# Transformer block with linear attention, delta rule, Fourier and convolution mixers

A Trainium2 kernel in Tile, and a series of changes to it. Each change is traced through the code, then its result is given.

The kernel first records every operation in a `Program`, with the views it reads and writes, then replays the chosen order under `tc.manual_schedule()`. Weights arrive as 282 chunks of eight 128x128 blocks; each chunk is loaded into a `wraw` buffer and split into `wh` and `wl`, and `mm3` issues three matmuls per product to recover precision. PSUM is handed out as whole banks, four of kind `st` and four of kind `sd`, while other temporaries share SBUF slots assigned by `place`. TensorE does the matmuls and transposes, ScalarE the activations and copies, VectorE the elementwise work, and the sync queue the transfers. `op` derives predecessors from overlapping reads and writes and treats all columns of a PSUM bank as one unit.

## The inputs

The reference program's inputs, by name, type and shape:

~~~text
x: float32 [1, 256, 1024]
mem: float32 [1, 256, 1024]
norm_w: float32 [1, 1024]
w_in: float32 [1, 1024, 6160]
gla_w_gate_up: float32 [1, 16, 512]
gla_b_gate: float32 [1, 512]
gla_norm_w: float32 [1, 256]
hgrn_lower_bounds: float32 [1, 512]
hgrn_norm_w: float32 [1, 128]
mem_norm_w: float32 [1, 1024]
w_mem_kv: float32 [1, 1024, 1024]
xattn_norm_w: float32 [1, 128]
w_out: float32 [1, 2048, 1024]
final_norm_w: float32 [1024]
meta_tokens_2: float32 [16, 1024]
norm_gains_2: float32 [1, 6, 1024]
ffn1_wi_2: float32 [1, 1024, 5632]
ffn1_wo_2: float32 [1, 2816, 1024]
ffn2_wi_2: float32 [1, 1024, 5632]
ffn2_wo_2: float32 [1, 2816, 1024]
w_in_2: float32 [1, 1024, 7184]
sconv_w_2: float32 [1, 3, 512]
dn_conv_w_2: float32 [1, 3, 1536]
dn_A_log_2: float32 [1, 2, 4]
dn_dt_bias_2: float32 [1, 2, 4]
dn_norm_2: float32 [1, 128]
w_fourier_2: float32 [1, 512, 1024]
w_sconv_out_2: float32 [1, 512, 1024]
w_dn_out_2: float32 [1, 512, 1024]
w_out_2: float32 [1, 1024, 1024]
~~~

## The kernel

This version passes the check below. Parts that the changes do not touch are left out, as marked.

~~~python
from contextlib import ExitStack
import numpy as np
import concourse.bass as bass
import concourse.tile as tile
from concourse import mybir
from concourse._compat import with_exitstack
F32 = mybir.dt.float32
F32R = mybir.dt.float32r
I32 = mybir.dt.int32
AF = mybir.ActivationFunctionType
ALU = mybir.AluOpType
AX = mybir.AxisListType
MUL, ADD, SUB = ALU.mult, ALU.add, ALU.subtract
P = 128
T1 = 256
NMETA = 16
T2 = T1 + NMETA
KD = 8
KF = 22
TPC = 8
NTILES = 2256
NCH = NTILES // TPC
EPS = 1e-6
HSCALE = 128.0 ** -0.5
LB_FLOOR = 1e-30
PV = {}
# ... lines 27 to 34 left out
NPV = _n
CM_NAMES = ["eye", "ones"] + [f"f{i}" for i in range(1, 6)] + ["ui", "li", "su", "sl"] + [
    f"b{i}" for i in range(1, 6)] + ["d16"]
CM = {n: i for i, n in enumerate(CM_NAMES)}
class Buf:
    n = 0
    def __init__(self, shape, dtype, kind):
        self.shape, self.dtype, self.kind = tuple(shape), dtype, kind
        self.cols = int(np.prod(shape[1:]))
        self.at = None
        Buf.n += 1
        self.id = Buf.n
        self.first = self.last = self.opener = self.pe = None
        self.wl, self.rl = [], []
    def ap(self):
        if self.at is None:
            self.at = self.make()
        a = self.at
        if len(self.shape) > 2:
            names = "abcd"[:len(self.shape) - 1]
            kw = {c: d for c, d in zip(names, self.shape[1:])}
            a = a.rearrange(f"p ({' '.join(names)}) -> p {' '.join(names)}", **kw)
        return a if self.shape[0] == P else a[0:self.shape[0]]
class View:
    def __init__(self, buf, p0, ix, chain, dtype):
        self.buf, self.p0, self.np_, self.ix, self.chain, self.dtype = buf, p0[0], p0[1], ix, chain, dtype
        self._m = None
    @property
    def shape(self):
        return (self.np_,) + self.ix.shape
    def _new(self, ix, step, p=None, dtype=None):
        return View(self.buf, p or (self.p0, self.np_), ix, self.chain + (step,), dtype or self.dtype)
    def __getitem__(self, key):
        key = key if isinstance(key, tuple) else (key,)
        a, b, _ = key[0].indices(self.np_)
        return self._new(self.ix[key[1:]], ("get", key), (self.p0 + a, b - a))
    def rearrange(self, pat, **kw):
        def parse(t):
            out, cur = [], None
            for w in t.replace("(", " ( ").replace(")", " ) ").split():
                if w == "(":
                    cur = []
                elif w == ")":
                    out.append(cur)
                    cur = None
                elif cur is None:
                    out.append([w])
                else:
                    cur.append(w)
            return out[1:]
        lhs, rhs = (parse(t) for t in pat.split("->"))
        size = dict(kw)
        for grp, d in zip(lhs, self.ix.shape):
            known = int(np.prod([size[c] for c in grp if c in size]))
            for c in grp:
                if c not in size:
                    size[c] = d // known
        names = [c for g in lhs for c in g]
        x = self.ix.reshape([size[c] for c in names])
        x = x.transpose([names.index(c) for g in rhs for c in g])
        x = x.reshape([int(np.prod([size[c] for c in g])) for g in rhs])
        return self._new(x, ("rearrange", pat, kw))
    def unsqueeze(self, ax):
        return self._new(np.expand_dims(self.ix, ax - 1), ("unsqueeze", ax))
    def to_broadcast(self, shape):
        return self._new(np.broadcast_to(self.ix, shape[1:]), ("to_broadcast", list(shape)))
    def bitcast(self, dt):
        return self._new(self.ix, ("bitcast", dt), dtype=dt)
    @property
    def mask(self):
        if self._m is None:
            b = np.zeros(self.buf.cols, np.uint8)
            b[self.ix.ravel()] = 1
            self._m = int.from_bytes(np.packbits(b).tobytes(), "big")
        return self._m
    def ap(self):
        a = self.buf.ap()
        for st in self.chain:
            if st[0] == "get":
                a = a[st[1]]
            elif st[0] == "rearrange":
                a = a.rearrange(st[1], **st[2])
            else:
                a = getattr(a, st[0])(st[1])
        return a
class KTiles:
    def __init__(self, tiles):
        self.tiles = tiles
    def __getitem__(self, key):
        if isinstance(key[1], int):
            return self.tiles[key[1]][(key[0],) + tuple(key[2:])]
        return KTiles([t[(key[0],) + tuple(key[2:])] for t in self.tiles[key[1]]])
def real(x):
    return x.ap() if isinstance(x, View) else x
class Op:
    light = False
class Program:
    LAT = {"pe": 200, "act": 145, "dve": 130, "sp": 0}
    SWITCH = 1300
    WINDOW = 800
    def __init__(self, slots):
        self.slots = slots
        self.ops = []
        self.bufs = []
        self.opened = {}
        self.bias = 0
        self.lead = False
    def buf(self, shape, dtype, kind=None, name=""):
        b = Buf(shape, dtype, kind)
        b.name = name
        self.bufs.append(b)
        return View(b, (0, shape[0]), np.arange(b.cols).reshape(shape[1:]), (), dtype)
    def op(self, eng, fn, reads, writes, dur, tset=None, behind=(), after=()):
        o = Op()
        o.eng, o.fn, o.dur, o.lat, o.tset = eng, fn, dur, self.LAT[eng], tset
        o.prio = len(self.ops) + self.bias
        o.lead = self.lead
        if eng != "pe" and any(isinstance(v, View) and v.buf.kind == "st" for v in reads):
            o.prio -= EVB
        o.opens, o.bufs = [], []
        preds = {b: 0 for b in behind}
        preds.update((b, 1) for b in after)
        touch = [(v, False) for v in reads if isinstance(v, View)] + [(v, True) for v in writes if isinstance(v, View)]
        for v, wr in touch:
            b = v.buf
            if b not in o.bufs:
                o.bufs.append(b)
                if b.opener is None:
                    assert wr, "read before it is written"
                    b.opener = o
                    if b.kind is not None:
                        o.opens.append(b)
                        seen = self.opened.setdefault(b.kind, [])
                        n = AHEAD.get(b.kind, 1)
                        for p in seen[-n - 2:len(seen) - n + 1]:
                            if p is not o:
                                preds.setdefault(p, 0)
                        seen.append(o)
                elif b.opener is not o:
                    preds.setdefault(b.opener, 0)
            p0, p1, m = v.p0, v.p0 + v.np_, v.mask
            if b.kind in ("st", "sd"):
                m = -1
            for lst in ((b.wl, b.rl) if wr else (b.wl,)):
# ... lines 179 to 298 left out
    CLASSES = (16, 64, 272, 544, 1088)
    def place(self, slack=400):
        def width(b):
            return min((c for c in self.CLASSES if c >= b.cols), default=b.cols)
        slots = []
        for b in sorted((b for b in self.bufs if b.kind is None and b.first is not None),
                        key=lambda b: (-width(b), b.first)):
            fit = None
            for n, (w, used) in enumerate(slots):
                gap = min((b.first - l if l <= b.first else f - b.last for f, l in used), default=0)
                if all(l + slack <= b.first or b.last + slack <= f for f, l in used):
                    if fit is None or (w, -gap) < fit[:2]:
                        fit = (w, -gap, n)
            if fit is None:
                slots.append((width(b), []))
                fit = (0, 0, len(slots) - 1)
            slots[fit[2]][1].append((b.first, b.last))
            b.slot = f"slot{fit[2]}"
        return sum(w for w, _ in slots)
WARM = 10
GAP = 8
GAP2 = 10
LEAD = 1000
MIX = (4, 5, 6, 7, 0)
MIXK = ("st",) * 4 + ("sd",) * 2
MIXR = ((1, 2), (3, 8), (9, 10), (11,))
AHEAD = {"sd": 2, "st": 1}
NLEAD = 1
SL = True
R2 = True
RF = True
NDH, NCQ = 2, 2
GA = True
XA = False
CUT = 0
LCUT = 1
EVB = 700
GKK = ("st", "sd", "sd", "sd")
N0 = 3
NL = (0, 0, 0)
CONV_LEAD = 500
CAPS = {"wraw": 4, "wh": 5, "wl": 5, "st": 4, "sd": 4}
SET_LNEXP = "natural_log_exp_and_others"
SET_SILU = "silu_and_others"
TC_KW = {}
TSET = {AF.Exp: SET_LNEXP, AF.Ln: SET_LNEXP, AF.Silu: SET_SILU, AF.Tanh: SET_SILU}
def _n(ap):
    r = 1
    for d in ap.shape[1:]:
        r *= int(d)
    return r
@with_exitstack
def kernel_body(ctx: ExitStack, tc: tile.TileContext, xT, memT, metaT, ws, pvd, wupd, cmd, dftd,
                      out, order, dbg=None):
    nc = tc.nc
    V, S, TE = nc.vector, nc.scalar, nc.tensor
    sbp = ctx.enter_context(tc.tile_pool(name="sb", bufs=1))
    psp = ctx.enter_context(tc.tile_pool(name="ps", bufs=1, space=bass.MemoryType.PSUM))
    drp = ctx.enter_context(tc.tile_pool(name="dr", bufs=1, space=bass.MemoryType.DRAM))
    WT = {"wraw": F32, "wh": F32R, "wl": F32R}
    slots = {}
    for k, n in CAPS.items():
        slots[k] = [sbp.tile([P, TPC * P], WT[k], name=f"{k}{i}", tag=f"{k}{i}") if k in WT else
                    psp.tile([P, 512], F32, name=f"{k}{i}", tag=f"{k}{i}") for i in range(n)]
    pr = Program(slots)
    def sb(shape, name, dt=F32, kind=None):
        return pr.buf(shape, dt, kind, name)
    def sbk(K, T, name, dt=F32):
        pairs = [sb([P, 2, T], name, dt) for _ in range(K // 2)]
        r = KTiles([pairs[k // 2][:, k % 2] for k in range(K)])
        r.pairs = pairs
        return r
    def bank(kind="sd"):
        return pr.buf([P, 512], F32, kind)
    def is_ap(x):
        return not isinstance(x, (int, float))
    def in_ps(*aps):
        return any(is_ap(a) and a.buf.kind in ("st", "sd") for a in aps)
    def emit(eng, call, reads, writes, dur, tset=None, behind=(), after=(), **kw):
        def fn():
            call(**{k: real(v) for k, v in kw.items() if v is not None})
        return pr.op(eng, fn, reads, writes, dur, tset, behind, after)
    def act(out, in_, func, scale=1.0, bias=0.0, accum=None, behind=()):
        dur = (51 if in_ps(in_) else 93) + 0.8334 * _n(in_) + 93 * (is_ap(scale) + is_ap(bias))
        return emit("act", S.activation, [in_, scale, bias], [out, accum], dur, TSET.get(func), behind,
                    out=out, in_=in_, func=func, bias=bias, scale=scale, accum_out=accum)
    def cpy(out, in_):
        return emit("act", S.copy, [in_], [out], (51 if in_ps(in_) else 93) + 0.8334 * _n(in_), out=out, in_=in_)
    def tt(out, a, b, op, behind=()):
        return emit("dve", V.tensor_tensor, [a, b], [out], 69 + _n(out) / 0.96, None, behind, out=out, in0=a, in1=b, op=op)
    def stt(out, a, s, b, op0, op1):
        return emit("dve", V.scalar_tensor_tensor, [a, s, b], [out], 69 + _n(out) / 0.96 + 61 * is_ap(s),
                    out=out, in0=a, scalar=s, in1=b, op0=op0, op1=op1)
    def ts(out, a, s1, op0, s2=None, op1=None):
        def fn():
            kw = {} if op1 is None else {"op1": op1}
            V.tensor_scalar(out=real(out), in0=real(a), scalar1=real(s1), scalar2=real(s2), op0=op0, **kw)
        return pr.op("dve", fn, [a, s1, s2], [out], 69 + _n(out) / (0.96 if in_ps(a) else 1.92) + 61 * is_ap(s1))
    def vcpy(out, in_):
        return emit("dve", V.tensor_copy, [in_], [out], 69 + _n(out) / (0.96 if in_ps(in_) else 1.92),
                    out=out, in_=in_)
    def recip(out, in_):
        return emit("dve", V.reciprocal, [in_], [out], 69 + 6.3 * _n(out), out=out, in_=in_)
    def reduce(out, in_, op):
        return emit("dve", V.tensor_reduce, [in_], [out], 69 + _n(in_) / 0.96, out=out, in_=in_, axis=AX.X, op=op)
    def pick(out, mask, data):
        return emit("dve", V.copy_predicated, [mask, data, out], [out], 69 + _n(out) / 0.96,
                    out=out, mask=mask, data=data)
    def mset(out, v):
        return emit("dve", V.memset, [], [out], 69 + _n(out) / 0.96, ap=out, constant=v)
    def dma(out, in_, behind=(), after=(), rate=360.0):
        n = _n(out) * int(out.shape[0]) * 4
        return emit("sp", nc.sync.dma_start, [in_], [out], n / rate, None, behind, after, out=out, in_=in_)
    def mm(ps, lhsT, rhs, start=True, stop=True, behind=()):
        o = emit("pe", TE.matmul, [lhsT, rhs], [ps], 4 * max(_n(rhs) / 2.4, _n(lhsT) / 2.4, 25) + 3,
                 None, behind, out=ps, lhsT=lhsT, rhs=rhs, start=start, stop=stop)
        o.light = False
        return o
    def mm3(ps, groups, start, stop):
        def fn():
            o = real(ps)
            for i, (a, b) in enumerate(groups):
                TE.matmul(o, real(a), real(b), start=start and i == 0, stop=stop and i == len(groups) - 1)
        return pr.op("pe", fn, [x for g in groups for x in g], [ps], len(groups) * (_n(ps) / 2.4 + 2.6))
    def mms(prods):
        def fn():
            for ps, a, b in prods:
                TE.matmul(real(ps), real(a), real(b), start=True, stop=True)
        dur = sum(4 * max(_n(b) / 2.4, _n(a) / 2.4) + 4 for _, a, b in prods)
        o = pr.op("pe", fn, [x for _, a, b in prods for x in (a, b)], [p[0] for p in prods], dur)
        o.light = True
        return o
    def tpose(ps, in_, ident):
        return emit("pe", TE.transpose, [in_, ident], [ps], max(100, _n(ps)) + 8, out=ps, in_=in_, identity=ident)
    stream = {"raw": {}, "n": 0}
    def load(c):
        while stream["n"] <= c:
            raw = sb([P, TPC * P], "wraw", F32, "wraw")
            n = 2 if stream["n"] < NDH else 1
            for i in range(n):
                sl = slice(i * TPC * P // n, (i + 1) * TPC * P // n)
                dma(raw[:, sl], ws[stream["n"]][:, sl])
            stream["raw"][stream["n"]] = raw
            stream["n"] += 1
    def take(name, k, m, n_=1):
        c, o = divmod(len(order), TPC)
        assert o + n_ <= TPC
        if o == 0:
            load(c)
            raw = stream["raw"].pop(c)
            h = stream["h"] = sb([P, TPC * P], "wh", F32R, "wh")
            l = stream["l"] = sb([P, TPC * P], "wl", F32R, "wl")
            n = 4 if c < NCQ else 2
            was, pr.bias = pr.bias, -CONV_LEAD
            for i in range(n):
                sl = slice(i * TPC * P // n, (i + 1) * TPC * P // n)
                cpy(h[:, sl], raw[:, sl])
                tt(l[:, sl], raw[:, sl], h[:, sl].bitcast(F32), SUB)
            pr.bias = was
        for i in range(n_):
            order.append((name, k, m + i))
        return stream["h"][:, o * P:(o + n_) * P], stream["l"][:, o * P:(o + n_) * P]
    pv = sb([P, NPV], "pv")
    xr = sbk(KD, T1, "xr")
    mr = sbk(KD, T1, "mr")
    dma(pv, pvd)
    def pc(name, i=0):
        o, w = PV[name]
        return pv[:, o + i:o + i + 1]
    wu = sb([P, P], "wu")
    mset(wu, 1.0)
# ... lines 470 to 474 left out
    def warm(n, behind=()):
        ps = bank()[:, 0:P]
        for i in range(n):
            mm(ps, wu, wu, behind=behind)
    warm(WARM)
    def silu(out, in_):
        silus.append(act(out, in_, AF.Silu, behind=lnexps))
    def preload(tset):
        pr.op("act", lambda: None, [], [], 0, tset, [silus[-1]])
    def split(H, L, src):
        cpy(H, src)
        tt(L, src, H.bitcast(F32), SUB)
    def split_scaled(H, L, src, col, behind=()):
        act(H, src, AF.Copy, scale=col, behind=behind)
        stt(L, src, col, H.bitcast(F32), MUL, SUB)
    def group(nms, K, xH, xL, T, kinds=(), t0s=None):
        pss = [bank(k) for k in kinds or ["st"] * len(nms)]
        t0s = t0s or [0] * len(nms)
        for k in range(K):
            for ps, (name, m), t in zip(pss, nms, t0s):
                wH, wL = take(name, k, m)
                h, l = xH[:, k, t:], xL[:, k, t:]
                mm3(ps[:, :T - t], [(wL, h), (wH, h), (wH, l)], k == 0, k == K - 1)
        return [ps[:, :T - t] for ps, t in zip(pss, t0s)]
    def groupA(name, ms, K, xH, xL, T):
        return group([(name, m) for m in ms], K, xH, xL, T)
    def groupB(name, nb, K, xH, xL, ntt=2):
        pss = [bank("st") for _ in range(ntt)]
        for k in range(K):
            wH, wL = take(name, k, nb * 4, 4)
            for t, ps in enumerate(pss):
                a, b = xH[:, k, t * P:(t + 1) * P], xL[:, k, t * P:(t + 1) * P]
                mm3(ps, [(a, wL), (a, wH), (b, wH)], k == 0, k == K - 1)
        return pss
    class SumSq:
        def __init__(self, T, name, nlate=2):
            self.T, self.name, self.acc, self.n, self.late = T, name, None, 0, []
            self.first_late = KD - nlate
        def add(self, src, scale=1.0, lead=False):
            q = sb([P, self.T], self.name + "_q")
            self.n += 1
            if self.n > self.first_late:
                pr.bias, pr.lead = -LEAD, lead
            act(q, src, AF.Square, scale=scale)
            pr.bias, pr.lead = 0, False
            if self.n > self.first_late:
                self.late.append(q)
            elif self.acc is None:
                self.acc = q
            else:
                tt(self.acc, self.acc, q, ADD)
        def total(self):
            ps = bank()[:, :self.T]
            mm(ps, cmv("ones"), self.acc, True, not self.late)
            pr.bias = -LEAD
            for q in self.late:
                self.end = mm(ps, cmv("ones"), q, False, q is self.late[-1])
            pr.bias = 0
            return ps
    def cuts(T, n):
        return [slice(i * T // n, (i + 1) * T // n) for i in range(n)]
    def rsqrt_le(out, ps, D, lbias=0.0, eps=None, lead=False):
        was, pr.bias, pr.lead = pr.bias, -LEAD if lead else 0, lead
        sls = cuts(_n(out), LCUT if lead else 1)
        for sl in sls:
            act(out[:, sl], ps[:, sl], AF.Ln, scale=1.0 / D, bias=c_eps if eps is None else eps)
        for sl in sls:
            o = act(out[:, sl], out[:, sl], AF.Exp, scale=-0.5, bias=lbias)
        pr.bias, pr.lead = was, False
        return o
    def log_sigmoid(out, x, tmp):
        act(tmp, x, AF.Abs)
        act(tmp, tmp, AF.Exp, scale=-1.0)
        act(tmp, tmp, AF.Ln, bias=c_one)
        stt(out, x, 0.0, tmp, ALU.min, SUB)
    def sigmoid(out, x, tmp):
        log_sigmoid(out, x, tmp)
        act(out, out, AF.Exp)
    xH, xL = sbk(KD, T1, "xH", F32R), sbk(KD, T1, "xL", F32R)
    for k in range(0, KD, 2):
        dma(xr.pairs[k // 2], xT[:, k:k + 2])
        load(k // 2)
    for k in range(KD):
        split_scaled(xH[:, k], xL[:, k], xr[:, k], pc("norm", k))
    cm = sb([P, len(CM_NAMES), P], "cm")
    def cmv(n):
        return cm[:, CM[n]]
    wup = sb([16, 512], "wup")
    def token_stats(src, name, behind=()):
        acc2 = None
        for pair in src.pairs:
# ... lines 566 to 569 left out
            else:
                tt(acc2, acc2, sq, ADD)
        acc = sb([P, T1], name + "_acc")
        tt(acc, acc2[:, 0], acc2[:, 1], ADD)
        ps = bank()
        mm(ps[:, :T1], cmv("ones"), acc)
        r = sb([P, T1], name + "_r")
        rsqrt_le(r, ps[:, :T1], 1024)
        ps2 = bank()
        for t in range(2):
            mm(ps2[:, t:t + 1], acc[:, t * P:(t + 1) * P], cmv("ones")[:, 0:1])
        rc = sb([P, 2], name + "_rc")
        rsqrt_le(rc, ps2[:, 0:2], 1024)
# ... lines 583 to 612 left out
    def linear_scores(a, qq, k, name):
# ... lines 614 to 618 left out
        def half(x, b, n):
            return x.rearrange("p u (n two b) -> p u n two b", two=2, b=b)[:, :, :, n]
        def queries(x, b):
            return x.rearrange("p t h (n two b) -> p (t h) n two b", two=2, b=b)[:, :, :, 1]
# ... lines 623 to 636 left out
        for lev in range(1, 9):
            b = 1 << (lev - 1)
            def part(x, n):
                return x.rearrange("p u (n two) -> p u n two", two=2)[:, :, :, n:n + 1]
            n = P // (2 * b)
# ... lines 642 to 685 left out
    def head_norm(pss, pt, cols, D, idx, both=None):
# ... lines 687 to 691 left out
        H, L = sb([P, T1], "hn_H", F32R), sb([P, T1], "hn_L", F32R)
# ... lines 693 to 714 left out
    def rounds(gens, width):
        live, gens = [], list(gens)
        while live or gens:
            if gens and len(live) < width:
                live.append(gens.pop(0))
            live = [g for g in live if next(g, live) is None]
# ... lines 721 to 764 left out
    def parts3(a, b):
        return [(a[1], b[0]), (a[0], b[0]), (a[0], b[1])]
    def pair(shape, name):
        return sb(shape, name + "H", F32R), sb(shape, name + "L", F32R)
# ... lines 769 to 875 left out
    def ffn(wi, wo, aH, aL, T, r, hid_cb):
# ... lines 877 to 892 left out
        for m in range(KD):
            (ps,) = groupA(wo, [m], KF, fH, fL, T)
            hid_cb(m, ps)
    y1 = sbk(KD, T2, "y1")
    sq1 = SumSq(T2, "sq1")
    def ffn1_out(m, ps):
        sq1.add(ps, lead=SL)
        act(y1[:, m], ps, AF.Copy, scale=hg[:, m:m + 1])
    ffn("ffn1_wi", "ffn1_wo", hH, hL, T2, rn, ffn1_out)
    ry = sb([P, T2], "ry")
    rsqrt_le(ry, sq1.total(), 1024, lead=True)
    warm(GAP, [sq1.end])
    h1 = sbk(KD, T2, "h1")
    nH, nL = sbk(KD, T2, "nH", F32R), sbk(KD, T2, "nL", F32R)
    sq2 = SumSq(T2, "sq2", NL[1])
    for k in range(KD):
        pr.bias, pr.lead = -LEAD if k < 4 else 0, k < NLEAD
        for c in cuts(T2, 2 if k < CUT else 1):
            tt(y1[:, k, c], y1[:, k, c], ry[:, c], MUL)
            tt(h1[:, k, c], y1[:, k, c], h0[:, k, c], ADD)
            split_scaled(nH[:, k, c], nL[:, k, c], h1[:, k, c], pv[:, g_o + 16 + k:g_o + 17 + k])
        pr.bias, pr.lead = 0, False
        sq2.add(h1[:, k])
    r2 = sb([P, T2], "r2")
    rsqrt_le(r2, sq2.total(), 1024, lead=R2)
    dma(cm[:, 7:17], cmd[:, 7:17], hold)
    bd = sb([P, 256], "bd")
    tm = sb([P, 4, T2 // 2], "tm")
    dma(bd, dftd[:, 0:256], hold)
    dma(tm, dftd[:, 256:256 + 4 * (T2 // 2)].rearrange("p (c t) -> p c t", c=4), hold)
    TQ = NMETA - 2
    CH = [(0, 16), (16, 128), (144, 128)]
    qkv_ps = {}
    first = MIX
    qt0 = [TQ if m < 4 else 0 for m in range(12)]
    ps, *pss = group([("dn_logit", 0)] + [("qkv", m) for m in first], KD, nH, nL, T2, MIXK,
                     [0] + [qt0[m] for m in first])
    qkv_ps.update(zip(first, pss))
    lg = sb([16, T2], "lg")
    tt(lg, ps[0:16], r2[0:16], MUL)
    lt = sb([P, 3, 16], "lt")
    mset(lt, 0.0)
    ps = bank()
    for c, (t0, n) in enumerate(CH):
        tpose(ps[0:n, c * 16:(c + 1) * 16], lg[:, t0:t0 + n], cmv("eye")[0:16, 0:16])
        vcpy(lt[0:n, c], ps[0:n, c * 16:(c + 1) * 16])
    beta = sb([P, 3, 8], "beta")
    btmp = sb([P, 3, 8], "btmp")
    sigmoid(beta, lt[:, :, 0:8], btmp)
    gdec = sb([P, 3, 8], "gdec")
    gx = sb([P, 3, 8], "gx")
    tt(gx, lt[:, :, 8:16], pv[:, do:do + 8].unsqueeze(1).to_broadcast([P, 3, 8]), ADD)
    act(gdec, gx, AF.Abs)
    act(gdec, gdec, AF.Exp, scale=-1.0)
    act(gdec, gdec, AF.Ln, bias=c_one)
    stt(gdec, gx, 0.0, gdec, ALU.max, ADD)
    tt(gdec, gdec, ea.unsqueeze(1).to_broadcast([P, 3, 8]), MUL)
    ts(gdec, gdec, -1.0, MUL)
    gdH, gdL = sb([P, 3, 8], "gdH", F32R), sb([P, 3, 8], "gdL", F32R)
    split(gdH, gdL, gdec)
    cmr = sb([P, 2, P], "cmr", F32R)
    cpy(cmr, cm[:, CM["su"]:CM["sl"] + 1])
    CMR = {"su": 0, "sl": 1}
    def pad_tile(name, t0=0):
        u = sb([P, T2 + 2], name)
        if t0 == 0:
            mset(u[:, 0:1], 0.0)
        mset(u[:, T2 + 1:T2 + 2], 0.0)
        return u
# ... lines 962 to 964 left out
    def conv3(dst, u, wcol, t0=0):
        act(dst, u[:, t0 + 1:T2 + 1], AF.Copy, scale=wcol(1))
        stt(dst, u[:, t0:T2], wcol(0), dst, MUL, ADD)
        stt(dst, u[:, t0 + 2:T2 + 2], wcol(2), dst, MUL, ADD)
    for ms in (first,) + MIXR:
        if ms[0] not in qkv_ps:
            qkv_ps.update(zip(ms, group([("qkv", m) for m in ms], KD, nH, nL, T2, (), [qt0[m] for m in ms])))
        for m in ms:
            part, h = divmod(m, 4)
            dst, ps, t0 = (qT, kT, vt)[part], qkv_ps[m], qt0[m]
            u = pad_tile("upad", t0)
            tt(u[:, t0 + 1:T2 + 1], ps, r2[:, t0:], MUL)
            t0 = NMETA if t0 else 0
            c = sb([P, T2], "cv")[:, t0:]
            conv3(c, u, lambda j: pc("dnconv", j * 12 + m), t0)
            if part == 2:
                act(dst[:, h], c, AF.Silu)
            else:
                act(c, c, AF.Silu)
                q = sb([P, T2], "cq")[:, t0:]
                act(q, c, AF.Square)
                pt = bank()[:, t0:T2]
                mm(pt, cmv("ones"), q)
                rsqrt_le(q, pt, 1.0, lbias=c_lhs if part == 0 else 0.0)
                tt(dst[:, h, t0:], c, q, MUL)
    ktok = [sb([P, 4, P], "ktok") for _ in range(3)]
    vtok = [sb([P, 4, P], "vtok") for _ in range(3)]
    for src, dst in ((kT, ktok), (vt, vtok)):
        for c, (t0, n) in enumerate(CH):
            ps = bank()
            for h in range(4):
                tpose(ps[0:n, h * P:(h + 1) * P], src[:, h, t0:t0 + n], cmv("eye"))
            cpy(dst[c][0:n].rearrange("p h d -> p (h d)"), ps[0:n])
    def ecols(c0, c1):
        n, m = CH[c0][1], c1 - c0
        e = sb([P, 5, m, 8], f"ecol{c0}")
        ps = bank()[:, 0:40 * m].rearrange("p (a c b) -> p a c b", c=m, b=8)
        for i, nm in enumerate(("ui", "li", "sl", "su")):
            mm(ps[0:n, i], cmv(nm)[0:n, 0:n], gdec[0:n, c0:c1])
        mm(ps[:, 4], cmv("ones")[0:n], gdec[0:n, c0:c1])
        act(e[0:n, 0:4], ps[0:n, 0:4], AF.Exp)
        act(e[:, 4], ps[:, 4], AF.Exp)
        return [e[:, :, c] for c in range(m)]
    ec = ecols(0, 1) + ecols(1, 3)
    def decay_maps(d, c, want_e):
# ... lines 1010 to 1012 left out
        for g in (gdH, gdL):
            G = sb([P, 4, P], "Gd", F32R)[0:n, :, 0:n]
# ... lines 1015 to 1037 left out
    def systems(c, dirs):
        t0, n = CH[c]
        N, AT = {}, {}
# ... lines 1041 to 1047 left out
        QD = {}
# ... lines 1049 to 1058 left out
    def level(N, W, X, n, d, lev, last=False):
# ... lines 1060 to 1063 left out
        Y = sb([P, 4, P], "Yi")[0:n, :, 0:n]
# ... lines 1065 to 1069 left out
        def half(x, i):
            return x.rearrange("p h (n two b) -> p h n two b", two=2, b=b)[:, :, :, i]
# ... lines 1072 to 1081 left out
    def parts(N, W, X, d, b, last):
# ... lines 1083 to 1085 left out
        def cut(t, r, c, h):
            return t[r[0]:r[1], h, c[0]:c[1]]
        def mat():
            return bank().rearrange("p (h i) -> p h i", h=4)
        ps = mat()
        mms([(cut(ps, y, x, h), cut(N, x, y, h), cut(X, x, x, h)) for x, y in fs for h in range(4)])
        Y = sb([P, 4, P], "Yi")
# ... lines 1093 to 1106 left out
    def inverse_small(key, N, n, d, nlev):
        W = sb([P, 4, P], "Wi")[0:n, :, 0:n]
        X = sb([P, 4, P], "Xi")[0:n, :, 0:n]
# ... lines 1110 to 1120 left out
    B = 16
    big = [(0, 1), (0, 2), (1, 1), (1, 2)]
    HS = 8 * (B * P + B)
    nd = [drp.tile([1, 4 * HS], F32, name=f"nd{i}", tag=f"nd{i}") for i in range(4)]
    xd = [drp.tile([P, B * B], F32, name=f"xd{i}", tag=f"xd{i}") for i in range(2)]
# ... lines 1126 to 1130 left out
    for c in range(3):
        N, AT, QD = systems(c, (0,) if c == 0 else (0, 1))
        for d in N:
            if c == 0:
                small = inverse_small((d, c), N[d], CH[c][1], d, 4)
            else:
# ... lines 1137 to 1140 left out
                src = flat.rearrange("(s x) -> s x", s=32)[:, 0:B * P].rearrange("s (j k) -> s j k", k=P)[:, :, 0:B]
                dma((Dt, Lt)[d][i * 32:(i + 1) * 32], src, after=[w], rate=60.0)
            dn_in[d, c] = (AT.get(d), QD[d])
    for _ in small:
# ... lines 1145 to 1150 left out
    for j in range(B - 1):
        n, m = B - 1 - j, j + 1
        pd = sb([P, 64], "pd")[:, 0:n * m].rearrange("p (r c) -> p r c", c=m)
        tt(pd, Lt[:, m:, j:j + 1].to_broadcast([P, n, m]), Rt[:, j:j + 1, 0:m].to_broadcast([P, n, m]), MUL)
        tt(Rt[:, m:, 0:m], Rt[:, m:, 0:m], pd, SUB)
    vcpy(Tt, Rt.rearrange("p r c -> p c r"))
    comp = []
    for i, (a, b) in enumerate(((Tt, Rt), (Rt, Tt))):
        ws_ = [dma(xd[i][sl], x[sl].rearrange("p r c -> p (r c)")) for sl, x in ((slice(0, 64), a), (slice(64, P), b))]
        t = sb([P, 16, B], "comp")
        dma(t, xd[i].rearrange("s x -> (s x)").rearrange("(g p i) -> p g i", g=16, i=B), after=ws_, rate=60.0)
        comp.append(t)
    uf = sb([P, 4, T2], "uf")
    HT = T2 // 2
    uo = sb([P, 4, HT], "uo")
    um = sb([P, 4, 2, P], "um")
    ur = sb([P, 4, P], "ur")[0:32 + HT - P - 1]
    for f0 in range(0, 4, 2):
        for i, ps in enumerate(groupA("u_f", [f0, f0 + 1], KD, nH, nL, T2)):
            tt(uf[:, f0 + i], ps, r2, MUL)
        lo, hi_ = uf[:, f0:f0 + 2, 1:HT], uf[:, f0:f0 + 2, HT + 1:T2][:, :, ::-1]
        tt(uo[:, f0:f0 + 2, 0:HT - 1], lo, hi_, SUB)
        tt(lo, lo, hi_, ADD)
        ps = bank().rearrange("p (f a x) -> p f a x", f=2, a=2)
        for i in range(2):
            mm(ps[:, i, 0], uf[:, f0 + i, 0:P], bd[:, 0:P])
            mm(ps[:, i, 1], uo[:, f0 + i, 0:P], bd[:, P:256])
        cpy(um[:, f0:f0 + 2], ps)
    ps = bank().rearrange("p (f x) -> p f x", f=4)
    for f in range(4):
        mm(ps[0:32, f], uf[:, f, P:P + 32], bd[:, 0:P])
        mm(ps[32:32 + HT - P - 1, f], uo[:, f, P:HT - 1], bd[:, P:256])
    cpy(ur, ps[0:32 + HT - P - 1])
    yH, yL = sb([P, 4, T1], "yH", F32R), sb([P, 4, T1], "yL", F32R)
    yf = sb([P, 4, T1], "yf")
    nl = HT + 1 - NMETA
    for f in range(4):
        ps = bank()[:, 0:2 * HT].rearrange("p (a o) -> p a o", a=2)
        mm(ps[:, 0], um[:, f, 0], tm[:, 0], True, False)
        mm(ps[:, 0], ur[:, f], tm[0:32 + HT - P - 1, 2], False, True)
        mm(ps[:, 1], um[:, f, 1], tm[:, 1], True, False)
        mm(ps[:, 1], ur[:, f], tm[0:32 + HT - P - 1, 3], False, True)
        sn = sb([P, HT], "sn")
        cpy(sn, ps[:, 1])
        tt(yf[:, f, 0:nl], ps[:, 0, NMETA - 1:], sn[:, NMETA - 1:], ADD)
        tt(yf[:, f, nl:], ps[:, 0, 0:HT - 1][:, ::-1], sn[:, 0:HT - 1][:, ::-1], SUB)
        split(yH[:, f], yL[:, f], yf[:, f])
    def inverse(key):
        d, c = key
        i = big.index(key)
        WX = []
        for t in comp:
            x = sb([P, 4, P], "Wi")
            if XA and t is comp[1]:
                for j in range(8):
                    act(x[:, :, j * B:(j + 1) * B], t[:, 4 * i:4 * i + 4], AF.Copy, scale=cmv("d16")[:, j * B:j * B + 1])
            else:
                tt(x.rearrange("p h (b i) -> p h b i", i=B),
                   t[:, 4 * i:4 * i + 4].unsqueeze(2).to_broadcast([P, 4, 8, B]),
                   cmv("d16").rearrange("p (b i) -> p b i", i=B).unsqueeze(1).to_broadcast([P, 4, 8, B]), MUL)
            WX.append(x)
        W, X = WX
        inv[key] = W
        yield from level(Ns[key], W, X, P, d, 5)
        yield from parts(Ns[key], W, X, d, 32, False)
        yield from parts(Ns[key], W, X, d, 64, True)
    work += [inverse(k) for k in big]
    while work:
        work = [w for w in work if next(w, work) is None]
    for kk_, v in dn_in.items():
        dn_in[kk_] = (inv[kk_],) + v
    def dn_chunk(d, c, Sin, want_state):
        t0, n = CH[c]
        W, AT, QD = dn_in[d, c]
        if Sin is None:
            R = vtok[c][0:n]
        else:
# ... lines 1228 to 1230 left out
            R = sb([P, 4, P], "Rr")
            neg = sb([P, 4], "neg")
            ts(neg, ec[c][:, d, d * 4:d * 4 + 4], -1.0, MUL)
            for h in range(4):
                stt(R[:, h], ps[:, h * P:(h + 1) * P], neg[:, h:h + 1], vtok[c][:, h], MUL, ADD)
        ps = bank()
        for h in range(4):
# ... lines 1238 to 1268 left out
    for h0_ in range(0, 4, 2):
        for i, ps in enumerate(groupA("z", [h0_, h0_ + 1], KD, nH[:, :, NMETA:], nL[:, :, NMETA:], T1)):
            h = h0_ + i
            tt(zs[:, h], ps, r2[:, NMETA:], MUL)
            act(zs[:, h], zs[:, h], AF.Silu)
    dn_gens = []
    def dn_head(h):
        b = bank()
        for c in (1, 2):
            n = len(terms[c])
            for i, (x, y) in enumerate(terms[c]):
                mm(b[:, (c - 1) * P:c * P], x[:, h], y[:, h], i == 0, i == n - 1)
        yield
        yield from head_norm([b[:, :T1]], b[:, T1:], [pc("dn_norm")], 128, h)
        tt(on[h], on[h], zs[:, h], MUL)
        split(dH[:, h], dL[:, h], on[h])
    for h in range(4):
        dn_gens.append(dn_head(h))
    rounds(dn_gens, 3)
    cH, cL = sb([P, 4, T1], "cH", F32R), sb([P, 4, T1], "cL", F32R)
    for j in range(4):
        pb_, pc_, ph_ = groupA("u_sc", [j, 4 + j, 8 + j], KD, nH[:, :, TQ:], nL[:, :, TQ:], T2 - TQ)
        u = pad_tile("upad", TQ)
        t = sb([P, T2], "sct")[:, TQ:]
        bt = sb([P, T1], "scb")
        tt(t, pc_, r2[:, TQ:], MUL)
        tt(u[:, TQ + 1:T2 + 1], ph_, r2[:, TQ:], MUL)
        tt(bt, pb_[:, NMETA - TQ:], r2[:, NMETA:], MUL)
        tt(u[:, TQ + 1:T2 + 1], u[:, TQ + 1:T2 + 1], t, MUL)
        c = sb([P, T1], "cv")
        conv3(c, u, lambda i: pc("sconv", i * 4 + j), NMETA)
        tt(bt, bt, c, MUL)
        split(cH[:, j], cL[:, j], bt)
    mg = sbk(KD, T1, "mg")
    gH, gL = sbk(KD, T1, "gH", F32R), sbk(KD, T1, "gL", F32R)
    def gate2(b, m):
        (pg,) = groupA("gate2", [b * 8 + m], KD, nH[:, :, NMETA:], nL[:, :, NMETA:], T1)
        e = sb([P, T1], "g2")
        g = sb([P, T1], "g2x")
        tt(g, pg, r2[:, NMETA:], MUL)
        silus.append(act(e, g, AF.Tanh, scale=0.5))
        return e
    for b, (wn, bH, bL) in enumerate((("w_fourier", yH, yL), ("w_sconv_out", cH, cL), ("w_dn_out", dH, dL))):
        if b == 2:
            ahead = [gate2(b, m) for m in range(KD)]
        for m in range(KD):
            e = ahead[m] if b == 2 else gate2(b, m)
            (py,) = groupA(wn, [m], 4, bH, bL, T1)
            if b == 0:
                stt(mg[:, m], e, 1.0, py, ADD, MUL)
            else:
                stt(e, e, 1.0, py, ADD, MUL)
                tt(mg[:, m], mg[:, m], e, ADD)
            if b == 2:
                act(gH[:, m], mg[:, m], AF.Copy, scale=0.5)
# ... lines 1324 to 1349 left out
    def ffn2_out(m, ps):
        sq5.add(ps, lead=SL)
        act(y3[:, m], ps, AF.Copy, scale=hg[:, 8 + m:9 + m])
# ... lines 1353 to 1376 left out
    for b in pr.bufs:
        if b.kind is None:
            b.make = lambda b=b: sbp.tile([P, b.cols], b.dtype, name=b.slot, tag=b.slot)
    with tc.manual_schedule():
        for o in seq:
            if o is SET_LNEXP:
                S.preload_act_table_set(SET_LNEXP)
            elif isinstance(o, Op):
                o.fn()
    if dbg == "plan":
        return pr
def _consts():
    j, i = np.meshgrid(np.arange(P), np.arange(P), indexing="ij")
    m = {"eye": j == i, "ones": j >= 0, "ui": j <= i, "li": j >= i, "su": j < i, "sl": j > i}
    m["d16"] = (j // 16) == (i // 16)
    for lev in range(1, 6):
        b = 1 << (lev - 1)
        same = (j // (2 * b)) == (i // (2 * b))
        f = same & ((j // b) % 2 == 0) & ((i // b) % 2 == 1)
        m[f"f{lev}"] = f
        m[f"b{lev}"] = f.T
    return np.ascontiguousarray(np.stack([m[n] for n in CM_NAMES], 1).astype(np.float32))
def _dft():
    f = np.arange(64)
    a = 2 * np.pi * (np.outer(f, f) % 64) / 64
    sc = 1.0 / np.sqrt(T2 * 64.0)
    z = np.zeros((64, 64))
    c, s = np.cos(a) * sc, np.sin(a) * sc
    bd = np.concatenate([np.block([[c, z], [z, c]]), np.block([[s, z], [z, s]])], 1)
    h = T2 // 2
    b = 2 * np.pi * (np.outer(np.arange(T2), np.arange(1, h + 1)) % T2) / T2
    co, si = np.cos(b), -np.sin(b)
    q = np.zeros((4, P, h))
    q[0], q[1] = co[0:P], si[1:P + 1]
    q[2, 0:h + 1 - P] = co[P:h + 1]
    q[3, 32:32 + h - P - 1] = si[P + 1:h]
    return np.ascontiguousarray(np.concatenate([bd, *q], 1).astype(np.float32))
def _fm(a):
    t, f = a.shape
    return np.ascontiguousarray(a.T.reshape(f // P, P, t).transpose(1, 0, 2))
def _cols(v):
    return np.asarray(v).reshape(-1, P).T
def host_inputs(inputs, order):
    g = {k: np.asarray(v) for k, v in inputs.items()}
    def padc(a):
        return np.concatenate([a, np.zeros((a.shape[0], P - a.shape[1]), a.dtype)], 1)
    w1, w2, kv = g["w_in"][0], g["w_in_2"][0], g["w_mem_kv"][0]
    mats = {
# ... lines 1425 to 1433 left out
    }
    ws = np.empty((NCH, P, TPC, P), np.float32)
    for n, (name, k, m) in enumerate(order):
        ws[n // TPC, :, n % TPC] = mats[name][k * P:(k + 1) * P, m * P:(m + 1) * P]
    vecs = {
        "norm": _cols(g["norm_w"]), "mem_norm": _cols(g["mem_norm_w"]), "final": _cols(g["final_norm_w"]),
# ... lines 1440 to 1445 left out
    }
    pv = np.ascontiguousarray(np.concatenate([vecs[n] for n in PV], 1))
    return {
        "xT": _fm(g["x"][0]), "memT": _fm(g["mem"][0]), "metaT": _fm(g["meta_tokens_2"]),
        "ws": ws.reshape(NCH, P, TPC * P), "pv": pv,
        "wup": np.ascontiguousarray(g["gla_w_gate_up"][0]), "cm": _consts(), "dft": _dft(),
    }
_SHAPES = {
    "xT": (P, KD, T1), "memT": (P, KD, T1), "metaT": (P, KD, NMETA), "ws": (NCH, P, TPC * P),
    "pv": (P, NPV), "wup": (16, 512), "cm": (P, len(CM_NAMES), P), "dft": (P, 256 + 4 * (T2 // 2)),
}
def kernel(**inputs):
    import concourse.bacc as _bacc
    import concourse.tile as _tile
    from concourse.bass_utils import run_bass_kernel_spmd as _run
    nc = _bacc.Bacc("TRN2", target_bir_lowering=False, num_devices=1)
    args = [nc.dram_tensor(f"in_{n}_dram", s, F32, kind="ExternalInput").ap() for n, s in _SHAPES.items()]
    args.append(nc.dram_tensor("out_0_dram", (P, KD, T1), F32, kind="ExternalOutput").ap())
    order = []
    with _tile.TileContext(nc) as tc:
        kernel_body(tc, *args, order)
    arrays = {f"in_{n}_dram": a for n, a in host_inputs(inputs, order).items()}
    r = _run(nc, [arrays], core_ids=[0])
    o = r.results[0]["out_0_dram"]
    return np.ascontiguousarray(o.transpose(2, 1, 0).reshape(1, T1, KD * P))
~~~

## The check

Each version is built for the chip and then run in the instruction-level simulator with its race detector on. The run must end, and the outputs must be finite and agree with the reference within bounds. A version can fail by a data race (a PSUM bank conflict among them), a semaphore race, a deadlock, NaN or inf, wrong values, a read of memory that it has not written, or a refusal by the build. The simulator fills memory that was never written with NaN and refuses most reads of bytes that still belong to an earlier tile. Tile gives a tile its slot at its first write; tiles of one tag take their slots in the order in which the code first writes them, while other ready work may be reordered; a deadlock over slots is found when the kernel is built.

## Change 1, to the kernel above

This one passes the check and is taken as given; a later change starts from it.

~~~diff
--- before.py
+++ after.py
@@ -149,8 +149,6 @@
         o.eng, o.fn, o.dur, o.lat, o.tset = eng, fn, dur, self.LAT[eng], tset
         o.prio = len(self.ops) + self.bias
         o.lead = self.lead
-        if eng != "pe" and any(isinstance(v, View) and v.buf.kind == "st" for v in reads):
-            o.prio -= EVB
         o.opens, o.bufs = [], []
         preds = {b: 0 for b in behind}
         preds.update((b, 1) for b in after)
@@ -323,20 +321,20 @@
 MIXK = ("st",) * 4 + ("sd",) * 2
 MIXR = ((1, 2), (3, 8), (9, 10), (11,))
 AHEAD = {"sd": 2, "st": 1}
-NLEAD = 1
+EV = 1000
+NLEAD = 0
 SL = True
-R2 = True
-RF = True
+R2 = False
+RF = False
 NDH, NCQ = 2, 2
-GA = True
+GA = False
 XA = False
 CUT = 0
 LCUT = 1
-EVB = 700
 GKK = ("st", "sd", "sd", "sd")
 N0 = 3
-NL = (0, 0, 0)
-CONV_LEAD = 500
+NL = (0, 1, 1)
+CONV_LEAD = 400
 CAPS = {"wraw": 4, "wh": 5, "wl": 5, "st": 4, "sd": 4}
 SET_LNEXP = "natural_log_exp_and_others"
 SET_SILU = "silu_and_others"
@@ -929,7 +927,9 @@
                      [0] + [qt0[m] for m in first])
     qkv_ps.update(zip(first, pss))
     lg = sb([16, T2], "lg")
+    pr.bias = -EV
     tt(lg, ps[0:16], r2[0:16], MUL)
+    pr.bias = 0
     lt = sb([P, 3, 16], "lt")
     mset(lt, 0.0)
     ps = bank()
@@ -973,7 +973,9 @@
             part, h = divmod(m, 4)
             dst, ps, t0 = (qT, kT, vt)[part], qkv_ps[m], qt0[m]
             u = pad_tile("upad", t0)
+            pr.bias = -EV
             tt(u[:, t0 + 1:T2 + 1], ps, r2[:, t0:], MUL)
+            pr.bias = 0
             t0 = NMETA if t0 else 0
             c = sb([P, T2], "cv")[:, t0:]
             conv3(c, u, lambda j: pc("dnconv", j * 12 + m), t0)
@@ -1293,8 +1295,8 @@
         bt = sb([P, T1], "scb")
         tt(t, pc_, r2[:, TQ:], MUL)
         tt(u[:, TQ + 1:T2 + 1], ph_, r2[:, TQ:], MUL)
+        tt(u[:, TQ + 1:T2 + 1], u[:, TQ + 1:T2 + 1], t, MUL)
         tt(bt, pb_[:, NMETA - TQ:], r2[:, NMETA:], MUL)
-        tt(u[:, TQ + 1:T2 + 1], u[:, TQ + 1:T2 + 1], t, MUL)
         c = sb([P, T1], "cv")
         conv3(c, u, lambda i: pc("sconv", i * 4 + j), NMETA)
         tt(bt, bt, c, MUL)
~~~

## Change 2, on top of change 1

~~~diff
--- before.py
+++ after.py
@@ -1189,9 +1189,9 @@
     for f in range(4):
         ps = bank()[:, 0:2 * HT].rearrange("p (a o) -> p a o", a=2)
         mm(ps[:, 0], um[:, f, 0], tm[:, 0], True, False)
-        mm(ps[:, 0], ur[:, f], tm[0:32 + HT - P - 1, 2], False, True)
+        mm(ps[:, 0], ur[0:HT + 1 - P, f], tm[0:HT + 1 - P, 2], False, True)
         mm(ps[:, 1], um[:, f, 1], tm[:, 1], True, False)
-        mm(ps[:, 1], ur[:, f], tm[0:32 + HT - P - 1, 3], False, True)
+        mm(ps[:, 1], ur[32:32 + HT - P - 1, f], tm[32:32 + HT - P - 1, 2], False, True)
         sn = sb([P, HT], "sn")
         cpy(sn, ps[:, 1])
         tt(yf[:, f, 0:nl], ps[:, 0, NMETA - 1:], sn[:, NMETA - 1:], ADD)
~~~

The change splits the contraction over `ur` so that each remainder matmul reads only its cosine or sine partitions, both against plane 2 of `tm`. Two things are to be checked: whether the `ur` rows left out of each matmul contribute nothing to its sum, and whether plane 2 of `tm` holds the sine rows at partitions 32 to 38 as `_dft` writes them.

`HT` is 136, so `HT + 1 - P` is 9 and `32 + HT - P - 1` is 39. `_dft` fills plane 2 only by `q[2, 0:h + 1 - P]`, rows 0 to 8. The rows 9 to 38 dropped from the first remainder matmul met zeros there, so its sum is unchanged.

The sine rows stand in `q[3, 32:32 + h - P - 1]`, and plane 2 is zero at partitions 32 to 38. The sine remainder is therefore lost, but values are compared only once the run has ended.

The operands' start partitions break the run earlier. Both remainder matmuls used to start at partition 0. Now `ur[0:HT + 1 - P, f]` sits in the 32-row tile at 0 and `ur[32:32 + HT - P - 1, f]` in the one at 32. Both write 136 columns on all 128 partitions of one `bank()`: bytes 0 to 543 and 544 to 1087 of its 2 KiB. The Trainium skill's "PSUM — Partial Sum Buffer" says different row tiles may not access one bank together and that software must synchronise them. The `um` matmul issued between them carries no wait on the first, so the two writes race.

Verdict: it fails with a data race.

Result: the version failed with a data race.

~~~text
PsumBankConflict: PSUM bank conflict (core 0): PE WRITE(sd2_83) and the earlier PE WRITE(sd2_83) both use PSUM bank 6, partitions 0-31, and nothing orders them: the earlier instruction is PE instruction #4086 and engine PE is only synchronized with PE instructions through #4079. PSUM collision: two Tensor Engine matmuls from different row tiles (stationary operands at SBUF partitions 0 and 32, tiling mode 32x128) write the same PSUM bank quadrant (partitions 0-127 and 0-127) without ordering. The PE array runs different row tiles of one tiling mode concurrently; on trn2 this is NRT error 1004 (PSUM_COLLISION) at 4 or more fp32 columns per matmul and silently wrong sums at 1-2 columns. Order the two with a semaphore wait, or put them on different banks. (neuron-cc's scheduler fences such pairs, in a pass concourse does not run; Tile serializes the accesses to each PSUM bank.)
[cut]
~~~

## Change 3, to the kernel above

~~~diff
--- before.py
+++ after.py
@@ -430,16 +430,18 @@
         return o
     def tpose(ps, in_, ident):
         return emit("pe", TE.transpose, [in_, ident], [ps], max(100, _n(ps)) + 8, out=ps, in_=in_, identity=ident)
-    stream = {"raw": {}, "n": 0}
-    def load(c):
-        while stream["n"] <= c:
-            raw = sb([P, TPC * P], "wraw", F32, "wraw")
+    stream = {"raw": {}, "n": 0, "part": 0}
+    def load(c, parts=9):
+        while stream["n"] <= c and parts:
             n = 2 if stream["n"] < NDH else 1
-            for i in range(n):
-                sl = slice(i * TPC * P // n, (i + 1) * TPC * P // n)
-                dma(raw[:, sl], ws[stream["n"]][:, sl])
+            i = stream["part"]
+            raw = stream["raw"].setdefault(stream["n"], None) or sb([P, TPC * P], "wraw", F32, "wraw")
             stream["raw"][stream["n"]] = raw
-            stream["n"] += 1
+            sl = slice(i * TPC * P // n, (i + 1) * TPC * P // n)
+            dma(raw[:, sl], ws[stream["n"]][:, sl])
+            parts -= 1
+            stream["part"] = (i + 1) % n
+            stream["n"] += i == n - 1
     def take(name, k, m, n_=1):
         c, o = divmod(len(order), TPC)
         assert o + n_ <= TPC
@@ -551,7 +553,10 @@
         log_sigmoid(out, x, tmp)
         act(out, out, AF.Exp)
     xH, xL = sbk(KD, T1, "xH", F32R), sbk(KD, T1, "xL", F32R)
-    for k in range(0, KD, 2):
+    for k in range(2):
+        dma(xr[:, k], xT[:, k])
+        load(0, 1)
+    for k in range(2, KD, 2):
         dma(xr.pairs[k // 2], xT[:, k:k + 2])
         load(k // 2)
     for k in range(KD):
@@ -917,9 +922,9 @@
     rsqrt_le(r2, sq2.total(), 1024, lead=R2)
     dma(cm[:, 7:17], cmd[:, 7:17], hold)
     bd = sb([P, 256], "bd")
-    tm = sb([P, 4, T2 // 2], "tm")
+    tm = sb([P, 10, T2 // 2], "tm")
     dma(bd, dftd[:, 0:256], hold)
-    dma(tm, dftd[:, 256:256 + 4 * (T2 // 2)].rearrange("p (c t) -> p c t", c=4), hold)
+    dma(tm, dftd[:, 256:256 + 10 * (T2 // 2)].rearrange("p (c t) -> p c t", c=10), hold)
     TQ = NMETA - 2
     CH = [(0, 16), (16, 128), (144, 128)]
     qkv_ps = {}
@@ -1164,7 +1169,8 @@
     HT = T2 // 2
     uo = sb([P, 4, HT], "uo")
     um = sb([P, 4, 2, P], "um")
-    ur = sb([P, 4, P], "ur")[0:32 + HT - P - 1]
+    nr = HT - P - 1
+    ur = sb([P, P], "ur")[0:64 + 4 * nr]
     for f0 in range(0, 4, 2):
         for i, ps in enumerate(groupA("u_f", [f0, f0 + 1], KD, nH, nL, T2)):
             tt(uf[:, f0 + i], ps, r2, MUL)
@@ -1176,20 +1182,23 @@
             mm(ps[:, i, 0], uf[:, f0 + i, 0:P], bd[:, 0:P])
             mm(ps[:, i, 1], uo[:, f0 + i, 0:P], bd[:, P:256])
         cpy(um[:, f0:f0 + 2], ps)
-    ps = bank().rearrange("p (f x) -> p f x", f=4)
-    for f in range(4):
-        mm(ps[0:32, f], uf[:, f, P:P + 32], bd[:, 0:P])
-        mm(ps[32:32 + HT - P - 1, f], uo[:, f, P:HT - 1], bd[:, P:256])
-    cpy(ur, ps[0:32 + HT - P - 1])
+    uc = sb([P, 4, 16], "uc")
+    us = sb([P, 4, nr], "us")
+    cpy(uc, uf[:, :, P:P + 16])
+    cpy(us, uo[:, :, P:HT - 1])
+    ps = bank()[:, 0:P]
+    mm(ps[0:64], uc.rearrange("p f t -> p (f t)"), bd[:, 0:P])
+    mm(ps[64:64 + 4 * nr], us.rearrange("p f t -> p (f t)"), bd[:, P:256])
+    cpy(ur, ps[0:64 + 4 * nr])
     yH, yL = sb([P, 4, T1], "yH", F32R), sb([P, 4, T1], "yL", F32R)
     yf = sb([P, 4, T1], "yf")
     nl = HT + 1 - NMETA
     for f in range(4):
         ps = bank()[:, 0:2 * HT].rearrange("p (a o) -> p a o", a=2)
         mm(ps[:, 0], um[:, f, 0], tm[:, 0], True, False)
-        mm(ps[:, 0], ur[:, f], tm[0:32 + HT - P - 1, 2], False, True)
+        mm(ps[:, 0], ur, tm[0:64 + 4 * nr, 2 + f], False, True)
         mm(ps[:, 1], um[:, f, 1], tm[:, 1], True, False)
-        mm(ps[:, 1], ur[:, f], tm[0:32 + HT - P - 1, 3], False, True)
+        mm(ps[:, 1], ur, tm[0:64 + 4 * nr, 6 + f], False, True)
         sn = sb([P, HT], "sn")
         cpy(sn, ps[:, 1])
         tt(yf[:, f, 0:nl], ps[:, 0, NMETA - 1:], sn[:, NMETA - 1:], ADD)
@@ -1406,10 +1415,11 @@
     h = T2 // 2
     b = 2 * np.pi * (np.outer(np.arange(T2), np.arange(1, h + 1)) % T2) / T2
     co, si = np.cos(b), -np.sin(b)
-    q = np.zeros((4, P, h))
+    q = np.zeros((10, P, h))
     q[0], q[1] = co[0:P], si[1:P + 1]
-    q[2, 0:h + 1 - P] = co[P:h + 1]
-    q[3, 32:32 + h - P - 1] = si[P + 1:h]
+    for f in range(4):
+        q[2 + f, 16 * f:16 * f + h + 1 - P] = co[P:h + 1]
+        q[6 + f, 64 + (h - P - 1) * f:64 + (h - P - 1) * (f + 1)] = si[P + 1:h]
     return np.ascontiguousarray(np.concatenate([bd, *q], 1).astype(np.float32))
 def _fm(a):
     t, f = a.shape
@@ -1452,7 +1462,7 @@
     }
 _SHAPES = {
     "xT": (P, KD, T1), "memT": (P, KD, T1), "metaT": (P, KD, NMETA), "ws": (NCH, P, TPC * P),
-    "pv": (P, NPV), "wup": (16, 512), "cm": (P, len(CM_NAMES), P), "dft": (P, 256 + 4 * (T2 // 2)),
+    "pv": (P, NPV), "wup": (16, 512), "cm": (P, len(CM_NAMES), P), "dft": (P, 256 + 10 * (T2 // 2)),
 }
 def kernel(**inputs):
     import concourse.bacc as _bacc
~~~

The change lets `load` issue a chunk in parts between the first `xr` transfers, and packs the four Fourier remainders into one `ur` with per-`f` planes in a ten-plane `tm`. Two things are to be checked: whether the rows of `ur` from `uc` and `us` match the rows `_dft` fills for each `f`, and whether `stream["part"]` makes both halves reach one `raw` buffer exactly once.

`nr` is 7, so `ur` has 92 rows. `uc` takes columns 128 to 143 of each `f`, giving row `16f + t`; `us` takes the 7 columns 128 to 134 of `uo`, giving row `64 + 7f + t`. The two matmuls fill `ps[0:64]` and `ps[64:92]`, all that `cpy` reads. `_dft` puts `co[128:137]` at rows `16f` to `16f + 8` of plane `2 + f`, and `si[129:136]` at rows `64 + 7f` to `64 + 7f + 6` of plane `6 + f`. Column `j` of `uo` stands for time `j + 1`, so the sine rows match. All other rows are zero, which removes the other three `f`. Array, `_SHAPES` and `tm` slice all end at 256 + 10 × 136 = 1616.

At `k` = 0, `load(0, 1)` stores a new `raw` under key 0, sends columns 0 to 511 and sets `part` to 1. At `k` = 1, `setdefault` returns that view, which is truthy; columns 512 to 1023 follow, `part` returns to 0 and `n` becomes 1. Each half reaches one buffer once, and `take` pops it only after `load(c)` has finished it.

Verdict: it passes the check.

Result: the version passed the check.

## Change 4, to the kernel above

~~~diff
--- before.py
+++ after.py
@@ -1403,13 +1403,13 @@
     z = np.zeros((64, 64))
     c, s = np.cos(a) * sc, np.sin(a) * sc
     bd = np.concatenate([np.block([[c, z], [z, c]]), np.block([[s, z], [z, s]])], 1)
-    h = T2 // 2
-    b = 2 * np.pi * (np.outer(np.arange(T2), np.arange(1, h + 1)) % T2) / T2
-    co, si = np.cos(b), -np.sin(b)
-    q = np.zeros((4, P, h))
+    t, o = np.arange(T2), np.arange(NMETA, T2)
+    b = 2 * np.pi * (np.outer(t, o) % T2) / T2
+    co, si, h = np.cos(b), -np.sin(b), T2 // 2
+    q = np.zeros((3, P, T1))
     q[0], q[1] = co[0:P], si[1:P + 1]
     q[2, 0:h + 1 - P] = co[P:h + 1]
-    q[3, 32:32 + h - P - 1] = si[P + 1:h]
+    q[2, 32:32 + h - P - 1] = si[P + 1:h]
     return np.ascontiguousarray(np.concatenate([bd, *q], 1).astype(np.float32))
 def _fm(a):
     t, f = a.shape
@@ -1452,7 +1452,7 @@
     }
 _SHAPES = {
     "xT": (P, KD, T1), "memT": (P, KD, T1), "metaT": (P, KD, NMETA), "ws": (NCH, P, TPC * P),
-    "pv": (P, NPV), "wup": (16, 512), "cm": (P, len(CM_NAMES), P), "dft": (P, 256 + 4 * (T2 // 2)),
+    "pv": (P, NPV), "wup": (16, 512), "cm": (P, len(CM_NAMES), P), "dft": (P, 4 * 256),
 }
 def kernel(**inputs):
     import concourse.bacc as _bacc
~~~

The change makes `_dft` build three planes of `T1` columns for outputs from `NMETA` on, with both remainders in plane 2, and resizes `dft` in `_SHAPES`. Two things are to be checked: whether the width of the array `_dft` returns equals the declared `4 * 256`, and whether the `tm` transfer and its matmuls in `kernel_body` address the planes and columns as `_dft` lays them out.

`bd` is 256 columns wide, and each of the three planes has `T1` = 256 columns. The returned array is 256 + 3 × 256 = 1024 wide, which equals the declared `4 * 256`. The shapes agree, so the input is accepted.

`kernel_body` still makes `tm` from columns 256 to 799 of `dftd`, cut by `c=4` into planes of 136. That range lies inside 1024, so the transfer is legal, but the cuts fall elsewhere. `tm[:, 0]` receives columns 0 to 135 of `q[0]`, which are outputs 16 to 151, where the folding code expects 1 to 136. `tm[:, 1]` receives the 120 remaining cosine columns of `q[0]` and then 16 columns of `q[1]`, although `um[:, f, 1]` needs sines. `tm[:, 2]` is columns 16 to 151 of `q[1]`, sines where `ur` needs the cosine remainder.

`yf` then takes `ps[:, 0, NMETA - 1:]`, whose first column 15 should be output 16 and is now output 31. These finite but misplaced sums pass through `yH` and `yL` into the `w_fourier` product and `mg`, so the output is wrong.

Verdict: it gives wrong values.

Result: the version gave wrong values.

~~~text
output 0 (1, 256, 1024): relative error 2.838e-01 (under 2e-2 is asked for); farthest at (0, 213, 649): -1.3673473596572876 for -3.69364070892334
~~~
